# A change to a kernel

A Trainium2 kernel in Tile. Each change is traced through the code before it is run; then its result is given, and at the end why.

## The inputs

From the reference program:

~~~python
D_MODEL = 1024
BATCH = 1
SEQ = 256
DEPTH = 2
HEAD_DIM = 64
GROUP_HEADS = 4
GROUP_WIDTH = GROUP_HEADS * HEAD_DIM
N_GROUPS = 4
D_MIX = N_GROUPS * GROUP_WIDTH
NSA_HEADS = GROUP_HEADS
GDN_HEADS = GROUP_HEADS
MLSTM_HEADS = GROUP_HEADS
CMP_STRIDE = 16
CMP_BLOCK = 2 * CMP_STRIDE
CMP_HIDDEN = 256
SLC_BLOCK = 64
N_SLC = 16
N_LOCAL_SLC = 2
WINDOW = 512
Q_BLOCK = 128
FORCE = 1e6
N_BUCKETS = 32
MAX_DISTANCE = 128
SC_WIDTH = 3
GDN_CONV = 4
GDN_CHUNK = 64
MLSTM_CHUNK = 64
D_FF = 2816
N_SUBLAYERS = 3
EPS = 1e-6
D_IN = sum(s for _, s in IN_LAYOUT)
kernel_name = "hymba_style_nsa_conv_gdn_mlstm_macaron"
~~~

The reference program's inputs, by name, type and shape:

~~~text
x: float32 [1, 256, 1024]
c: float32 [1, 1024]
ada_w: float32 [2, 1024, 9216]
ada_b: float32 [2, 9216]
norm_g: float32 [2, 3, 1024]
ffn1_w13: float32 [2, 1024, 5632]
ffn1_w2: float32 [2, 2816, 1024]
ffn2_w13: float32 [2, 1024, 5632]
ffn2_w2: float32 [2, 2816, 1024]
w_in: float32 [2, 1024, 3484]
b_in: float32 [2, 3484]
q_norm_g: float32 [2, 64]
k_norm_g: float32 [2, 64]
cmp_pos: float32 [2, 32, 64]
cmp_k_w1: float32 [2, 2048, 256]
cmp_k_w2: float32 [2, 256, 64]
cmp_v_w1: float32 [2, 2048, 256]
cmp_v_w2: float32 [2, 256, 64]
t5_table: float32 [32, 4]
sc_conv_w: float32 [2, 3, 256]
gdn_conv_w: float32 [2, 4, 768]
gdn_A_log: float32 [2, 4]
gdn_dt_bias: float32 [2, 4]
gdn_norm_g: float32 [2, 64]
mlstm_f_bias: float32 [2, 4]
mlstm_norm_g: float32 [2, 64]
mix_norm_g: float32 [2, 2, 256]
w_out: float32 [2, 1024, 1024]
~~~

## The kernel

This version passes the check below. Parts that the changes do not touch are left out, as marked.

~~~python
import math
from contextlib import ExitStack
import numpy as np
import concourse.bass as bass
import concourse.tile as tile
from concourse import mybir
from concourse._compat import with_exitstack
F32 = mybir.dt.float32
F32R = mybir.dt.float32r
AF = mybir.ActivationFunctionType
ALU = mybir.AluOpType
I32 = mybir.dt.int32
# ... lines 13 to 15 left out
D = 1024
T = 256
# ... lines 18 to 20 left out
KD = D // 128
# ... lines 22 to 37 left out
FEAT = [("k0", _half("c_k", 0)), ("k1", _half("c_k", 1)), ("q0", _half("c_q", 0)), ("q1", _half("c_q", 1)),
# ... lines 39 to 45 left out
FIDX = {n: i for i, (n, _) in enumerate(FEAT)}
# ... lines 47 to 59 left out
ADA_ORDER = []
# ... lines 61 to 100 left out
def _layout(i):
# ... lines 102 to 105 left out
    a["xT"] = np.ascontiguousarray(f["x"][0].T.reshape(KD, 128, T).transpose(1, 0, 2))
    a["cb"] = np.ascontiguousarray(np.broadcast_to(f["c"].reshape(1, D), (128, D)))
    aw = f["ada_w"].transpose(0, 2, 1).reshape(L, 3, 3, 8, 128, D)
    order = np.array(ADA_ORDER)
    aw = aw[:, order[:, 0], order[:, 1], order[:, 2]]
    a["adaw"] = np.ascontiguousarray(aw)
    for n in ("ffn1", "ffn2"):
        w = np.empty((L, NF, 3, 128, 8, 128), np.float32)
        for l in range(L):
            for h in range(2):
                w[l, :, h] = f[n + "_w13"][l][:, h * FF:(h + 1) * FF].reshape(KD, 128, NF, 128).transpose(2, 1, 0, 3)
            w[l, :, 2] = f[n + "_w2"][l].reshape(NF, 128, 8, 128)
        a[n] = w.reshape(L, NF, 3, 128, 1024)
    wi = f["w_in"].reshape(L, KD, 128, -1).transpose(0, 2, 1, 3)
    a["winf"] = np.stack([wi[:, :, :, c].reshape(L, 128, 1024) for _, c in FEAT], 1)
# ... lines 121 to 131 left out
    for l in range(L):
        put(l, "norm", f["norm_g"][l].reshape(24, 128).T)
        put(l, "ada", f["ada_b"][l].reshape(3, 3, 8, 128)[order[:, 0], order[:, 1], order[:, 2]].T)
        put(l, "bin", np.stack([f["b_in"][l][c] for _, c in FEAT], 1))
# ... lines 136 to 156 left out
def trunk(ctx: ExitStack, tc: tile.TileContext, a: dict, out: bass.AP, dbg=None):
    nc = tc.nc
    sync = nc.sync
    class InOrder:
# ... lines 161 to 164 left out
        def __getattr__(self, name):
            f = getattr(self.engine, name)
            def call(*args, **kw):
                r = f(*args, **kw)
                if self.on and name != "dma_start":
                    if self.last is not None:
                        order(r, self.last)
# ... lines 172 to 175 left out
    const = ctx.enter_context(tc.tile_pool(name="const", bufs=1))
    wk = ctx.enter_context(tc.tile_pool(name="wk", bufs=1))
    pp = ctx.enter_context(tc.tile_pool(name="pp", bufs=1, space=PSUM))
    dp = ctx.enter_context(tc.tile_pool(name="dp", bufs=1, space=DRAM))
    BUFS = {"tc": 8, "tp": 8, "td": 4, "ta": 5, "tk": 2, "ty": 4, "smc": 12, "sma5": 1, "smd": 12, "sma": 10, "raw": 4,
            "wh": 3, "wl": 3, "bg": 3, "bx": 3, "gp": 2, "th": 5}
    PBUFS = {"ab": 2, "c": 3, "y": 3}
    def mm(o, lhsT, rhs, start=True, stop=True):
        return pe.matmul(o, lhsT, rhs, start=start, stop=stop, skip_group_check=True)
    tr = pe.transpose
    def P(name, tag):
        return pp.tile([128, 512], F32, tag=tag, bufs=PBUFS[tag], name=name)
    def TT(name, tag, dtype=F32):
        return wk.tile([128, 512], dtype, tag=tag, bufs=BUFS[tag], name=name)
    def SM(shape, name, tag, dtype=F32):
        return wk.tile(shape, dtype, tag=tag, bufs=BUFS[tag], name=name)
    def BG(name, tag="bg"):
        return wk.tile([128, 1024], F32, tag=tag, bufs=BUFS[tag], name=name)
    def split_into(hi, lo, x, eng=dve):
        act.copy(hi, x)
        eng.tensor_tensor(lo, x, hi.bitcast(F32), op=ALU.subtract)
        return hi, lo
    def split(x, shape, name, tags, eng=dve):
        hi = wk.tile(shape, F32R, tag=tags[0], bufs=BUFS[tags[0]], name=name + "h")
        lo = wk.tile(shape, F32R, tag=tags[1], bufs=BUFS[tags[1]], name=name + "l")
        return split_into(hi, lo, x, eng)
    def split_y(x, name):
        t = wk.tile([128, 2, 512], F32R, tag="ty", bufs=BUFS["ty"], name=name)
        return split_into(t[:, 0], t[:, 1], x)
    unit_no = [0]
    def raw_unit(src, n, name, tag="raw"):
        r = BG(name, tag)[:, :n]
        sync.dma_start(r, src)
        return r
    def unit(src, n, name, wide=False, eng=dve, tag="raw"):
        i = unit_no[0] = unit_no[0] + 1
        r = raw_unit(src, n, name, tag)
        return split(r, [128, n], name, ("bg", "bx") if wide and i % 2 else ("wh", "wl"), eng)
    def mm3(o, a_, b_, ca, cb, start, stop):
        mm(o, a_[0][ca], b_[0][cb], start=start, stop=False)
        mm(o, a_[0][ca], b_[1][cb], start=False, stop=False)
        mm(o, a_[1][ca], b_[0][cb], start=False, stop=stop)
    def ROW(name, dtype=F32):
        return wk.tile([4, T], dtype, tag="th", bufs=BUFS["th"], name=name)
    def F(name, tag):
        return wk.tile([128, T], F32, tag=tag, bufs=BUFS[tag], name=name)
    def order(inst, after):
        tc.add_manual_dep(inst.ins, after.ins.name,
                          mybir.DependencyInfo(mybir.DependencyClass.NoSync, mybir.DependencyReason.DATA),
                          reason="issue order")
    def dump(n, t):
        if dbg is not None and n in dbg:
            sync.dma_start(dbg[n], t)
    xT = const.tile([128, KD, T], F32, name="xT")
    hH = const.tile([128, KD, T], F32R, name="hH")
    hL = const.tile([128, KD, T], F32R, name="hL")
    hT = (hH, hL)
# ... lines 233 to 245 left out
    def load_par(l, after=None):
        PAR[l] = wk.tile([128, NPL - NP0], F32, tag="par", bufs=1, name=f"par{l}")
        if after is not None:
            order(dve.memset(PAR[l][:, 0:1], 0.0), after)
# ... lines 250 to 286 left out
    def ada_load(q, tag):
        if ada_next[0] < 72 * L:
            l, i = divmod(ada_next[0], 72)
            ada_next[0] += 1
            w = BG(f"aw{l}_{i}", tag)
            q.dma_start(w, a["adaw"][l, i])
            ada_ahead.append((w, l, i))
    def ada_use(after=None, each=False):
        if not ada_ahead:
            return
        w, l, i = ada_ahead.pop(0)
        r = dve.scalar_tensor_tensor(w, w, 1.0, cond, op0=ALU.mult, op1=ALU.mult, accum_out=mod[:, l, i:i + 1])
        if after is not None:
            order(r, after)
# ... lines 301 to 311 left out
    def ada_step(n=1, after=None, q=pool, each=False, tag="ty"):
        for _ in range(n):
            ada_load(q, tag)
            ada_use(after, each)
# ... lines 316 to 323 left out
    def late_loads(after):
        load_par(0, after)
        order(dve.memset(cst[:, 128:129], 0.0), after)
# ... lines 327 to 330 left out
        for i in range(2):
            oh.append(TT(f"oh{i}", "tc")[:33])
            order(pool.memset(oh[i][:, 0:1], 0.0), after)
            pool.dma_start(oh[i], a["onehot"][:, 512 * i:512 * i + 512])
    def late_table(after):
        act.copy(cstR, cst[:, 0:384])
        dve.tensor_copy(Vb[:, :, 64], C("blk"))
        for i in range(2):
# ... lines 339 to 341 left out
            act.copy(s[:4], p[:4])
# ... lines 343 to 345 left out
        for g in range(2):
            cf.append(TT(f"cf{g}", "tc")[:15].rearrange("p (h t) -> p h t", h=2))
            pool.dma_start(cf[g], bass.AP(tensor=tab.tensor, offset=tab.offset + 224 + 1024 * g, ap=[[2032, 15], [512, 2], [1, T]]))
            pool.dma_start(BT[:, 2 * g:2 * g + 2], bass.AP(tensor=tabr.tensor, offset=tabr.offset + 127 + 1024 * g, ap=[[2047, 128], [512, 2], [1, T]]))
    def late_bias(after):
# ... lines 351 to 360 left out
    def par_consts(after):
        for l in range(L):
            order(dve.tensor_copy(nA[:, l], PA(l, "alog")), after)
# ... lines 364 to 366 left out
    def rsq(x, name, tag):
        shape = list(x.shape)
        y, t, p = (SM(shape, f"{name}_{c}", tag) for c in "ytp")
# ... lines 370 to 399 left out
    def summed(k):
        pool.tensor_tensor(norm["sq"][0], norm["sq"][0], norm["sq"].pop(k), op=ALU.add)
    hF = []
    def hf32(k):
        return hF[k // 4][:, k % 4]
    def early_activations(l, s):
        hF[:] = [wk.tile([128, 4, T + 1], F32, tag="ty", bufs=BUFS["ty"], name=f"hF{l}{s}{i}") for i in range(2)]
    def scaled(l, s, k):
        act.activation(hf32(k)[:, :T], xT[:, k], AF.Copy, scale=modA[:, l, s, k:k + 1])
    def shifts(l, s, k0=0, k1=KD):
        for k in range(k0, k1, 4):
            n = min(k1, k + 4) - k
            act.copy(hF[k // 4][:, k % 4:k % 4 + n, T:T + 1], modS[:, l, s, k:k + n, None])
    def normed_f(l, k):
        act.activation(hf32(k)[:, :T], hs.pop(k), AF.Identity, bias=modS[:, l, 1, k:k + 1])
    def token_sums(l, s, one=ones[:, 0:1], tag="y"):
        ms = norm["ms"] = P(f"ms{l}{s}", tag)
        sqs = list(norm["sq"].values())
# ... lines 418 to 427 left out
    def token_kept():
        act.copy(rsS, norm["rs"])
    hs = {}
    def normed_x(l, s, k):
        hs[k] = F(f"h{k}", "td")
        r = dve.scalar_tensor_tensor(hs[k], xT[:, k], modA[:, l, s, k:k + 1], rsS, op0=ALU.mult, op1=ALU.mult)
        if "ada" in norm:
            order(r, norm.pop("ada"))
    def normed_hi(l, s, k):
        act.activation(hH[:, k, :T], hs[k], AF.Identity, bias=modS[:, l, s, k:k + 1])
    def normed_lo(l, s, k):
        dve.scalar_tensor_tensor(hL[:, k, :T], hs.pop(k), modS[:, l, s, k:k + 1], hH[:, k, :T].bitcast(F32),
                                 op0=ALU.add, op1=ALU.subtract)
    def normed(l, s):
        for k in range(KD):
# ... lines 443 to 446 left out
        normed_lo(l, s, KD - 2)
        normed_lo(l, s, KD - 1)
    def early_banks():
        return [P(f"e{i}", ("c", "c", "c", "ab", "ab", "y")[i])[:, :T + 1] for i in range(6)]
    def early_step(ps, ws, group, k):
        for i in group:
            mm(ps[i], ws[i][:, 128 * k:128 * k + 128], hf32(k), start=(k == 0), stop=(k == KD - 1))
    def grown(p, l, s, d):
        c = d % 2
        dve.scalar_tensor_tensor(xT[:, d], p[:, c * T:c * T + T], modG[:, l, s, d:d + 1], xT[:, d],
                                 op0=ALU.mult, op1=ALU.add)
    def finish(y, last, l, s, nxt):
        if nxt is not None:
            early_activations(*nxt)
            shifts(*nxt)
        for e in (pe, dve):
            e.switch(True)
        for i in range(4):
            last(i)
        for d in range(KD):
            grown(y[d // 2], l, s, d)
            if nxt is None:
                sync.dma_start(out[:, d], xT[:, d])
            else:
                scaled(*nxt, d)
                square(d)
                if d:
                    summed(d)
    TAIL, AHEAD, PRE = 1, 2, 3
    ROOT, SPREAD = 9, 14
    ALL = slice(None)
    ETAG = {(0, 0): "raw", (0, 1): "raw", (1, 0): "wh", (1, 1): "wl", (2, 0): "bg", (2, 1): "bx"}
    class Half:
# ... lines 480 to 491 stand in the diff
        def high(self, f, i):
            h = self.piece(f, i, 0)
            self.part[f, i] = self.part[f, i], h
            act.copy(h, self.part[f, i][0])
        def low(self, f, i, eng):
            r, h = self.part.pop((f, i))
            o = self.piece(f, i, 1)
            eng.tensor_tensor(o, r, h.bitcast(F32), op=ALU.subtract)
            self.W[f, i] = h, o
        def unit(self, f, parts=range(3), eng=dve, tag="raw"):
            if f < NF:
                for i in parts:
                    self.load(f, i, tag)
                    self.high(f, i)
                    self.low(f, i, eng)
        def early(self, blocks, k):
            if self.e is None:
                self.e = early_banks()
            early_step(self.e, {b: self.W[b // 2, b % 2] for b in blocks}, blocks, k)
        def shift(self, f, h):
            if h == 0:
                self.sh[f] = SM([128, 2], f"sh{f}", "smd")
            dve.tensor_copy(self.sh[f][:, h:h + 1], self.e[2 * f + h][:, T:])
        def rooted(self, f, h):
            if h == 0:
# ... lines 517 to 523 left out
        def gated_hi(self, f):
            self.G[f] = wk.tile([128, 2, T], F32R, tag="tp", bufs=BUFS["tp"], name=f"g{f}")
            act.copy(self.G[f][:, 0], self.sl[f][:, :T])
        def gated_lo(self, f):
            g = self.G[f]
            dve.tensor_tensor(g[:, 1], self.sl.pop(f)[:, :T], g[:, 0].bitcast(F32), op=ALU.subtract)
            self.G[f] = g[:, 0], g[:, 1]
        def up(self, f, p, half, k, start):
            mm3(p[:, half * T:half * T + T], self.W[f, half], hT, (ALL, slice(128 * k, 128 * k + 128)), (ALL, k), start, k == KD - 1)
        def gated(self, f, p):
            sl = self.sl[f] = F(f"sl{f}", "td")
            act.activation(sl, p[:, :T], AF.Silu)
            r = dve.tensor_mul(sl, sl, p[:, T:])
            self.gated_hi(f)
            self.gated_lo(f)
            return r
        def down(self, f, d):
            mm3(self.y[d // 2][:, (d % 2) * T:(d % 2) * T + T], self.W[f, 2], self.G[f], (ALL, slice(128 * d, 128 * d + 128)),
                (ALL, ALL), f == 0 and d % 2 == 0, f == NF - 1)
# ... lines 543 to 546 left out
        def start(self, first):
            l, s = self.l, self.s
            if first:
# ... lines 550 to 556 left out
                for j in range(KD):
# ... lines 558 to 564 left out
                for k in range(KD):
# ... lines 566 to 568 left out
                    if k + 1 < KD:
                        self.rooted_x(k + 1)
                    self.modulated(k)
                    for b in range(2 * PRE + 2):
                        w = self.W[b // 2, b % 2][k // 4]
                        mm(self.e[b // 2][:, (b % 2) * T:(b % 2) * T + T], w[:, 128 * (k % 4):128 * (k % 4) + 128], hf32(k)[:, :T],
                           start=(k == 0 and b % 2 == 0), stop=(k == KD - 1))
                    if k + 1 < KD:
                        ada_use(each=True)
                    dve.tensor_tensor(hL[:, k], hf32(k)[:, :T], hH[:, k].bitcast(F32), op=ALU.subtract)
                self.unit(self.pre, range(2))
            else:
                for k in range(KD):
# ... lines 582 to 594 left out
            for f in range(PRE + 1 if first else 0):
                self.gated(f, self.e[f])
            for f in range(0 if first else PRE):
# ... lines 598 to 605 left out
            for f in range(self.pre + first, self.pre + 2):
# ... lines 607 to 609 left out
        def first_loads(self):
            last = [None]
            def queued(o, i):
                r = sync.dma_start(o, i)
                if last[0] is not None:
                    order(r, last[0])
                last[0] = r
            for f in range(PRE + 1):
                for i in range(2):
                    if f < 2:
                        self.W[f, i] = [TT(f"we{f}_{i}{c}", "tc") for c in range(2)]
                    else:
                        w = BG(f"we{f}_{i}", ("wh", "wl", "bg", "bx")[2 * f + i - 4])
                        self.W[f, i] = [w[:, 0:512], w[:, 512:1024]]
            def weights(c):
                o = 256 * (c % 2)
                for f in range(PRE + 1):
                    for i in range(2):
                        queued(self.W[f, i][c // 2][:, o:o + 256], self.src[self.l, f, i][:, 256 * c:256 * c + 256])
            for j in range(2):
                queued(xT[:, 4 * j:4 * j + 4], a["xT"][:, 4 * j:4 * j + 4])
            for k in range(KD):
                for j in range(2):
                    w = BG(f"aw0_{ada_next[0]}", "raw")
                    queued(w, a["adaw"][0, ada_next[0]])
                    ada_ahead.append((w, 0, ada_next[0]))
                    ada_next[0] += 1
                if k in (0, 1, 3):
                    weights({0: 0, 1: 1, 3: 2}[k])
                if k == 4:
                    weights(3)
        def rooted_x(self, k):
            dve.tensor_mul(hf32(k)[:, :T], xT[:, k], rsS)
        def modulated(self, k):
            l, s = self.l, self.s
            act.activation(hf32(k)[:, :T], hf32(k)[:, :T], AF.Identity, bias=modS[:, l, s, k:k + 1], scale=modA[:, l, s, k:k + 1])
            act.copy(hH[:, k], hf32(k)[:, :T])
        def run(self, n_ada, first=False):
            FT = ("c", "ab", "c", "c") if first else ("c", "c", "ab", "c")
            done = 0
            for f in range(self.pre, NF):
                self.unit(f + AHEAD, range(2))
                self.unit(f + AHEAD, range(2, 3), pool)
                p = P(f"ab{f}", FT[f % 4])
# ... lines 654 to 660 stand in the diff
                    LATE[f](g)
                if f == self.pre:
                    self.y = [P(f"y{i}", "y" if i < 3 else "ab") for i in range(4)]
                while done < max(f - 1 - (f == self.pre), 0) and done < NF - TAIL:
                    for d in range(8):
                        self.down(done, d)
                    done += 1
            while done < NF - TAIL:
                for d in range(8):
                    self.down(done, d)
                done += 1
    def mixer(l, a1, a2):
        held = {}
        def bcol(n):
            i = FIDX[n]
            return PA(l, "bin")[:, i:i + 1]
        def hbcol(n):
# ... lines 678 to 698 stand in the diff
            return act.activation(o, i, AF.Identity, bias=bcol(n))
        def tanh_half(o, i, n):
            return act.activation(o, i, AF.Tanh, bias=hbcol(n), scale=0.5)
        def hf(t, u):
            return t[:, u * T:u * T + T]
        def v2(t):
            return t.rearrange("p (j t) -> p j t", j=2)
        def v4(t):
            return t.rearrange("p (h i) -> p h i", h=4)
        def hr(u):
            return slice(64 * u, 64 * u + 64)
        def v8(t):
            return t.rearrange("p (t h d) -> p t h d", t=2, h=4)
        def turn_back(nt, name, tag):
            p = P(name, tag)
            for t in range(2):
                for j in range(2):
                    tr(p[:, j * T + t * 128:j * T + t * 128 + 128], nt[:, t * T + j * 128:t * T + j * 128 + 128], ident)
            return p
        negb = negR[:, None, :].to_broadcast([128, 4, 128])
        idb = ident[:, None, :].to_broadcast([128, 4, 128])
        def mb(n, w=128):
            return C(n)[:, None, :].to_broadcast([128, 4, w])
        tok = kr = qr = DQ = DK = og = zb = zS = cs = bs = None
        ALL = slice(None)
        Y, wo = {}, {}
        def outp(p, g, d, u, start, stop):
            mm(p[:, (d % 2) * T:(d % 2) * T + T], wo[g][u][:, 128 * d:128 * d + 128], Y[g][:, u * T:u * T + T], start, stop)
            if d == KD - 1:
                used(f"wo{2 * g + u}")
        def placed_on(n, u, o):
            nonlocal tok, kr, qr, DQ, DK, og, zb, zS, cs, bs
            m = n + str(u)
            if n == "k":
                kr = TT("kr", "tp") if u == 0 else kr
                biased(hf(kr, u), o, ("ksw", "kvc")[u])
            elif n == "aq":
                qr = TT("qr", "tp") if u == 0 else qr
                biased(hf(qr, u), o, m)
            elif n == "dq":
                DQ = TT("DQ", "tp") if u == 0 else DQ
                biased(hf(DQ, u), o, m)
            elif n == "dk":
                DK = TT("DK", "tp") if u == 0 else DK
                dve.tensor_scalar(hf(DK, u), o, bcol(m), 0.125, op0=ALU.add, op1=ALU.mult)
            elif n == "o":
                og = TT("og", "tp") if u == 0 else og
                tanh_half(hf(og, u), o, m)
            elif n == "z":
                zb, zS = (TT("zb", "td"), TT("zS", "tp")) if u == 0 else (zb, zS)
                biased(hf(zb, u), o, m)
                tanh_half(hf(zS, u), o, m)
            elif n == "c":
                cs = TT("cs", "tp") if u == 0 else cs
                biased(hf(cs, u), o, m)
            elif n == "x":
                dve.scalar_tensor_tensor(upad[:, u, 2:], o, bcol(m), hf(cs, u), op0=ALU.add, op1=ALU.mult)
            elif n == "b":
                bs = TT("bs", "tp") if u == 0 else bs
                biased(hf(bs, u), o, m)
        def dense(name):
            banks = held["banks"]
            if name[0] == "W":
                g = int(name[1])
                wo[g] = take(f"wo{2 * g}", f"wo{2 * g + 1}")
                if g == WORD[0]:
                    for d in range(8):
                        for u in range(2):
                            outp(po[d // 2], g, d, u, u == 0 and d % 2 == 0, False)
                            yield
                    return
                for i in range(4):
                    p = banks[f"{name}.{i}"] = P(f"pw{g}{i}", "ab")
# ... lines 772 to 780 stand in the diff
                    for t in range(2):
                        banks[f"td{t}"] = P(f"p_td{t}", "ab")
                c = NTA + 256
                for t in range(2):
                    for k in range(2):
                        mm(banks[f"td{t}"][:, :c], hf32(2 * u + k)[:, t * 128:t * 128 + 128], w[:, k * c:k * c + c],
                           start=(u == 0 and k == 0), stop=(u == 3 and k == 1))
                        if t and k:
                            used(name)
                        yield
                return
            if u == 0:
                banks[n] = P("hid" if n == "h" else f"p_{name}", "ab")
            p = banks[n]
            if n == "h":
                s, q = divmod(u, 4)
# ... lines 797 to 808 stand in the diff
        held["banks"], going = {}, {}
        def step(name, n=1):
            if name not in going:
                going[name] = dense(name)
            for _ in range(n):
                next(going[name], None)
        def token_major(t):
            nonlocal tok
            if tok is None:
                tok = wk.tile([128, 2, NTA], F32, tag="tok", name="tok")
            dve.tensor_add(tok[:, t], held["banks"][f"td{t}"][:, :NTA], PA(l, "tokb"))
        def token_major_v(t):
            dve.tensor_add(dvaug[:, t, :, 0:64], held["banks"][f"td{t}"][:, NTA:NTA + 256].rearrange("p (h d) -> p h d", h=4),
                           PA(l, "dvb").rearrange("p (h d) -> p h d", h=4))
        def placed_on_all(n):
            p = held["banks"].pop(n)
            if n[0] == "W":
                i = int(n[-1])
                grown(p, l, 1, 2 * i)
                grown(p, l, 1, 2 * i + 1)
            elif n == "h":
                held["hidS"] = wk.tile([128, 512], F32, tag="hid", bufs=1, name="hidS")
                act.copy(held["hidS"], p)
            else:
                for u in range(2):
                    placed_on(n, u, hf(p, u))
        for i, n in enumerate(("gn", "mn")):
            dve.tensor_scalar(hgn[:, l, i:i + 1], PA(l, n), 0.5, None, op0=ALU.mult)
# ... lines 837 to 843 stand in the diff
            n = ("k0", "k1", "q0", "q1", "v0", "v1")[j]
            if j % 2 == 0:
                cvs[n[0]] = TT("cv" + n[0], "tc")
            o = hf(cvs[n[0]], j % 2)
            sh = held["sh" + n] = SM([128, 1], "sh" + n, "smd")
            dve.tensor_mul(o, pe6[j][:, :T], rsS)
            dve.tensor_add(sh, pe6[j][:, T:], bcol(n))
        def padded(n, u):
            conv_in(n, u, held[f"sh{n}{u}"], hf(cvs[n], u))
        sil, cvs = {}, {}
        KQ = BG("KQ").rearrange("p (j c t) -> p j c t", j=2, c=2)
        def conv_in(n, u, bias, src):
            if u == 0:
                held["gp" + n] = wk.tile([128, 2, 3 + T], F32, tag="gp", bufs=BUFS["gp"], name="gp" + n)
                pool.memset(held["gp" + n][:, :, 0:3], 0.0)
            act.activation(held["gp" + n][:, u, 3:], src, AF.Identity, bias=bias)
        def taps(n, u):
            j = 2 * "kqv".index(n) + u
            gp, o = held["gp" + n], hf(cvs[n], u)
            w = PA(l, "gconv")[:, 4 * j:4 * j + 4]
            dve.tensor_scalar(o, gp[:, u, 0:T], w[:, 0:1], None, op0=ALU.mult)
            for i in range(1, 4):
                dve.scalar_tensor_tensor(o, gp[:, u, i:i + T], w[:, i:i + 1], o, op0=ALU.mult, op1=ALU.add)
        def tanh_of(n):
            sil[n] = v2(TT("silv", "tc")) if n == "v" else KQ[:, :, "kq".index(n), :]
            act.activation(sil[n], v2(cvs[n]), AF.Tanh, scale=0.5)
        def silu(n):
            dve.scalar_tensor_tensor(sil[n], sil[n], 1.0, v2(cvs[n]), op0=ALU.add, op1=ALU.mult)
        AP0 = [BG(f"AP0{q}", "bx").rearrange("p (u c i) -> p u c i", u=2, c=2) for q in range(2)]
        AP1 = BG("AP1", "bx").rearrange("p (h c i) -> p h c i", h=4, c=2)
# ... lines 874 to 891 left out
        W0 = v4(BG("W0"))
        W1 = v4(TT("W1", "td"))
        As, Ti, Tt, Qs = [None, None], [None, None], [None, None], [None, None]
        def four(name, lhs, rhs, plus=False):
            p = P(name, "c")
            for h in range(4):
                s = slice(h * 128, h * 128 + 128)
# ... lines 899 to 930 left out
        def inv_u(t):
            p_at[t] = P(f"at{t}", "c")
# ... lines 933 to 935 left out
        def inv_w(t):
            if level[t] == 128:
                Tt[t] = TT(f"Tt{t}", "tc")
                act.copy(Tt[t], p_at[t])
            else:
                Tt[t] = wk.tile([128, 2, 3 + T], F32, tag="gp", bufs=BUFS["gp"], name=f"Tt{t}")[:, 0, :T]
                act.copy(Tt[t], p_at[t][:, :T])
# ... lines 943 to 950 left out
        def inv_n(t):
            Tn[t] = TT(f"T{t}", "tc")
            act.copy(ordered(Tn[t], level[t], 1), halves(Ti[t][:, T:], level[t]))
# ... lines 954 to 985 left out
        def biases(b, t, u):
            n = 128 * (t + 1)
            if u == 0:
                E = v4(TT(f"E{b}{t}", "ta")) if t == 0 else v4(BG(f"E{b}{t}", "raw"))
# ... lines 990 to 1006 left out
        def kept(b, t, s):
            pt = Pts[b, t, s] = TT(f"pt{b}{t}{s}", "ta")
            act.copy(pt, held["et", b, t, s])
# ... lines 1010 to 1016 left out
        def early(group, k):
            early_step(pe6, W6, group, k)
            if k == KD - 1:
# ... lines 1020 to 1025 left out
        a1.last(0)
        a1.last(1)
        shifts(l, 1)
        grown(a1.y[0], l, 0, 0)
        scaled(l, 1, 0)
        grown(a1.y[0], l, 0, 1)
        a1.last(2)
        a1.last(3)
        grown(a1.y[1], l, 0, 2)
        square(0)
        grown(a1.y[1], l, 0, 3)
        square(1)
        grown(a1.y[2], l, 0, 4)
# ... lines 1039 to 1046 left out
        grown(a1.y[2], l, 0, 5)
        square(5)
        grown(a1.y[3], l, 0, 6)
# ... lines 1050 to 1055 left out
        grown(a1.y[3], l, 0, 7)
# ... lines 1057 to 1095 left out
        undone(2)
        normed_x(l, 1, 3)
        normed_x(l, 1, 1)
        normed_f(l, 1)
        undone(3)
        normed_f(l, 3)
        normed_x(l, 1, 2)
        normed_f(l, 4)
        normed_x(l, 1, 5)
        normed_f(l, 2)
        normed_f(l, 5)
        normed_x(l, 1, 6)
        normed_f(l, 6)
        normed_x(l, 1, 7)
        normed_f(l, 7)
        step("aq0", 2)
        undone(4)
        step("aq0", 2)
        step("aq0", 4)
        step("aq1", 2)
        padded("q", 0)
        undone(0)
        undone(5)
        step("aq1", 5)
        padded("q", 1)
        taps("q", 1)
# ... lines 1122 to 1128 stand in the diff
        ada_use()
        ada_load(sync, "raw")
# ... lines 1131 to 1136 stand in the diff
        step("td3", 4)
        ada_use()
        ada_load(sync, "raw")
        token_major(0)
        token_major_v(0)
        token_major(1)
        step("ksw")
        z8 = SM([128, 2, 8], "z8", "smc")
        dve.tensor_add(z8, tok[:, :, 0:8], PA(l, "dtf")[:, None, :].to_broadcast([128, 2, 8]))
        dve.tensor_scalar(z8[:, :, 4:8], z8[:, :, 4:8], -1.0, None, op0=ALU.mult)
        ex = SM([128, 2, 24], "ex", "smc")
        dve.scalar_tensor_tensor(ex[:, :, 0:8], z8, -1.0, z8, op0=ALU.mult, op1=ALU.min)
        dve.tensor_scalar(ex[:, :, 8:24], tok[:, :, 8:24], -1.0, 60.0, op0=ALU.mult, op1=ALU.min)
        token_major_v(1)
        step("ksw", 7)
# ... lines 1152 to 1157 stand in the diff
        ada_use()
        ada_load(sync, "raw")
        act.activation(ex, ex, AF.Exp)
        step("kvc")
        lt = SM([128, 2, 8], "lt", "smc")
        dve.tensor_scalar(lt, ex[:, :, 0:8], 2.0, None, op0=ALU.add)
        dve.reciprocal(lt, lt)
        dve.tensor_mul(lt, ex[:, :, 0:8], lt)
        lq = SM([128, 2, 8], "lq", "smc")
        dve.tensor_mul(lq, lt, lt)
        lp = SM([128, 2, 8], "lp", "smc")
        dve.tensor_scalar(lp, lq, ATANH[-1], None, op0=ALU.mult)
        for n in ATANH[-2::-1]:
            dve.scalar_tensor_tensor(lp, lp, n, lq, op0=ALU.add, op1=ALU.mult)
        dve.scalar_tensor_tensor(lp, lp, 1.0, lt, op0=ALU.add, op1=ALU.mult)
        sp = SM([128, 2, 8], "sp", "smc")
        dve.tensor_scalar(sp, z8, 0.0, None, op0=ALU.max)
        dve.scalar_tensor_tensor(sp, lp, 2.0, sp, op0=ALU.mult, op1=ALU.add)
        gl = SM([128, 2, 4], "gl", "smc")
        dve.tensor_mul(gl, sp[:, :, 0:4], nA[:, l, None, :].to_broadcast([128, 2, 4]))
        glh = SM([128, 2, 4], "glh", "smc", F32R)
        gll = SM([128, 2, 4], "gll", "smc", F32R)
        padded("k", 1)
        step("kvc")
        step("dq0", 2)
        step("dq0", 5)
        ada_use()
        ada_load(sync, "raw")
# ... lines 1186 to 1190 left out
        act.copy(glh, gl)
# ... lines 1192 to 1200 left out
        ada_load(sync, "raw")
# ... lines 1202 to 1206 left out
        dve.tensor_tensor(na, bb, tok[:, :, 24:28], op=ALU.subtract)
        dve.tensor_tensor(aa, tok[:, :, 24:28], bb, op=ALU.subtract)
# ... lines 1209 to 1216 left out
        dve.tensor_tensor(gll, gl, glh.bitcast(F32), op=ALU.subtract)
# ... lines 1218 to 1228 left out
        def decays(t):
            for g in (glh, gll):
                ugt = TT(f"ug{t}", "tc", F32R)
                pool.tensor_tensor(v4(ugt), utb, g[:, t, :, None].bitcast(F32).to_broadcast([128, 4, 128]), op=ALU.mult)
                ug[t].append(ugt)
# ... lines 1234 to 1236 left out
        ada_load(sync, "raw")
# ... lines 1238 to 1256 left out
        seg0 = BG("seg0").rearrange("p (h i) -> p h i", h=4)
# ... lines 1258 to 1270 left out
        placed_on_all("dq")
# ... lines 1272 to 1288 left out
        ada_load(sync, "raw")
# ... lines 1290 to 1305 left out
        MV = wk.tile([128, 2, 16, 32], F32, tag="ty", bufs=BUFS["ty"], name="MV")
        pool.memset(MV[:, :, :, 16:], 0.0)
        for s in range(2):
            for u in range(2):
                src = kr[64 * s:64 * s + 64, T:T + 256].rearrange("p (n c) -> p n c", c=16)
                for q in range(2):
                    dve.tensor_copy(MV[64 * u:64 * u + 64, s, 8 * q:8 * q + 8, 0:15],
                                    src[:, q:q + 15, u::2].rearrange("p n c -> p c n"))
# ... lines 1314 to 1322 left out
        ada_load(sync, "raw")
        act.copy(nMs[0], negM)
        step("c1", 3)
        kr_()
        for b in range(2):
            act.copy(KB[hr(1 - b), b], KB[hr(b), b])
# ... lines 1329 to 1341 left out
        ada_load(sync, "raw")
# ... lines 1343 to 1346 left out
        ada_load(sync, "raw")
# ... lines 1348 to 1363 left out
        ada_load(sync, "raw")
        step("h0")
        biases(0, 1, 1)
        dve.tensor_tensor(nMs[1], negM, nMs[0].bitcast(F32), op=ALU.subtract)
# ... lines 1368 to 1375 left out
        mm(p_mw2, identR, negb, start=False)
# ... lines 1377 to 1390 left out
        dve.tensor_tensor(em, p_nm[:, 0:8].rearrange("p (t h) -> p t h", t=2), bb, op=ALU.subtract)
# ... lines 1392 to 1400 left out
        ada_load(sync, "raw")
# ... lines 1402 to 1433 left out
        def taps_b(u):
            w = PA(l, "sconv")[:, 3 * u:3 * u + 3]
            o = hf(cs, u)
# ... lines 1437 to 1442 left out
        ada_load(sync, "raw")
# ... lines 1444 to 1459 left out
        ada_load(sync, "raw")
# ... lines 1461 to 1471 left out
        placed_on_all("dk")
# ... lines 1473 to 1491 left out
        ada_load(sync, "raw")
# ... lines 1493 to 1516 left out
        ada_load(sync, "raw")
# ... lines 1518 to 1546 left out
        ada_load(sync, "raw")
# ... lines 1548 to 1553 left out
        yB = wk.tile([128, 512], F32, tag="ty", bufs=BUFS["ty"], name="yB")
        for u in range(2):
            dve.scalar_tensor_tensor(hf(yB, u), hf(cs, u), PA(l, "mixb")[:, u:u + 1], p_rb, op0=ALU.mult, op1=ALU.mult)
# ... lines 1557 to 1596 left out
        ada_load(sync, "raw")
# ... lines 1598 to 1632 left out
        ada_load(sync, "raw")
# ... lines 1634 to 1664 left out
        inv_r(0)
        step("W1")
        inv_w(0)
        inv_t(0)
        inv_n(1)
        inv_v(1)
        placed_on_all("o")
        kc = SM([128, 15], "kc", "sma")
        dve.tensor_copy(kc, p_kc[:, 0:15])
        ks = SM([128, 15], "ks", "sma")
        dve.tensor_mul(ks, kc, kc)
        dve.tensor_tensor(Vb[:, :, 0:64], p_kc[:, None, 64:128].to_broadcast([128, 4, 64]),
                          C("blk")[:, :, None].to_broadcast([128, 4, 64]), op=ALU.mult)
        p_mc = P("msc", "y")
        mm(p_mc[:15, 0:1], ks[0:64], ones[0:64, 0:1])
        turned(0, 0, 0)
        inv_q(1)
        xk = SM([15, 1], "xk", "sma")
        dve.tensor_scalar(xk, p_mc[:15, 0:1], 1.0 / 64, EPS, op0=ALU.mult, op1=ALU.add)
        rk = rsq(xk, "rk", "sma")
        step("W1")
        ada_use()
        dve.tensor_scalar(og, og, 1.0, hgn[:, l, 1:2], op0=ALU.add, op1=ALU.mult)
        inv_a(1)
        step("W1", 2)
        inv_v(0)
# ... lines 1691 to 1698 stand in the diff
        inv_r(1)
        step("W1")
        p_rc = P("rkc", "y")
        mm(p_rc[:, 0:15], rk.to_broadcast([15, 128]), ident[:15, 0:15])
        inv_u(1)
        for u in range(2):
            dve.scalar_tensor_tensor(kcb[hr(u), 15 * u:15 * u + 15], kc[hr(u)], gk[hr(u), l:l + 1], p_rc[hr(u), 0:15],
                                     op0=ALU.mult, op1=ALU.mult)
        step("z0", 2)
        inv_r(0)
        step("z0")
        inv_w(1)
        inv_t(1)
        step("z0", 2)
        ada_use()
        kept(0, 0, 0)
        inv_w(0)
        p_nd = turn_back(nd, "nDt", "y")
        step("z0")
        yD = wk.tile([128, 512], F32, tag="ty", bufs=BUFS["ty"], name="yD")
        dve.tensor_mul(yD, og, p_nd)
        dump("yD", yD)
        p_sc = P("sc", "y")
        for t in range(2):
            for q in range(2):
                c = 60 * t + 30 * q
# ... lines 1725 to 1734 left out
        dve.tensor_tensor(sc, sc, mx[:, :, :, None].to_broadcast([128, 2, 4, 15]), op=ALU.subtract)
# ... lines 1736 to 1761 left out
        act.copy(pcs, p_ec[:, :T])
# ... lines 1763 to 1767 left out
        act.copy(U[:, 0], p_u1[:, :T].rearrange("p (h d) -> p h d", h=4))
# ... lines 1769 to 1788 left out
        dve.tensor_tensor(vp[:, 1], vp[:, 1], p_r2[:, :T].rearrange("p (h d) -> p h d", h=4), op=ALU.subtract)
        gather(1, 0, held["pc", 1])
        yA = wk.tile([128, 512], F32, tag="ty", bufs=BUFS["ty"], name="yA")
# ... lines 1792 to 1799 left out
        act.copy(U[:, 1], p_u2[:, :T].rearrange("p (h d) -> p h d", h=4))
# ... lines 1801 to 1822 left out
        sqo = TT("sqo", "tc")
        act.activation(sqo, oC, AF.Square)
        xo = SM([128, 2, 4], "xo", "smc")
        dve.tensor_reduce(xo, v8(sqo), AX.X, ALU.add)
        dve.scalar_tensor_tensor(xo, xo, 1.0 / 64, xq2, op0=ALU.mult, op1=ALU.add)
        ro = rsq(xo, "ro", "smc")
        no = TT("no", "tc")
        dve.tensor_tensor(v8(no), v8(oC), ro[:, :, :, None].to_broadcast([128, 2, 4, 64]), op=ALU.mult)
        placed(1)
        dump("yA", yA)
        step("W3", 4)
        turned_y(0)
        p_oc = turn_back(no, "oCt", "c")
        placed(0)
        Y[0] = yA
        dve.scalar_tensor_tensor(zS, zS, 1.0, zb, op0=ALU.add, op1=ALU.mult)
        placed_on_all("W3.2")
        po = [P(f"po{i}", "y" if i < 3 else "ab") for i in range(4)]
        step("W0")
        yC = wk.tile([128, 512], F32, tag="ty", bufs=BUFS["ty"], name="yC")
        dve.scalar_tensor_tensor(yC, zS, hgn[:, l, 0:1], p_oc, op0=ALU.mult, op1=ALU.mult)
        dump("yC", yC)
        Y[2] = yC
        step("W0", 3)
        step("W0", 11)
        step("W0")
# ... lines 1849 to 1855 stand in the diff
                    outp(po[i], WORD[1], d, u, False, u == 1)
        early_activations(l, 2)
        last(0)
        shifts(l, 2)
        for d in range(KD):
            if d % 2 == 0 and d < 6:
                last(d // 2 + 1)
            grown(po[d // 2], l, 1, d)
            scaled(l, 2, d)
            square(d)
            if d:
                summed(d)
        for f, i in ((3, 0), (3, 1), (4, 0), (0, 2)):
            a2.load(f, i)
        for k in range(3):
            a2.early(range(4), k)
        token_sums(l, 2)
        token_root()
        a2.early(range(4), 3)
        for k in range(4):
            a2.early((4, 5), k)
            if k == 1:
                token_spread(l, 2)
                token_kept()
        for k in range(4, KD):
            a2.early(range(6), k)
        for k in range(KD):
# ... lines 1883 to 1886 left out
            if k in (1, 3):
                a2.high(3, k // 2)
        normed_lo(l, 2, KD - 1)
        a2.low(3, 0, dve)
        a2.low(3, 1, dve)
        a2.high(0, 2)
        a2.low(0, 2, pool)
        a2.load(4, 1)
        a2.load(1, 2)
        for f in range(PRE):
            a2.shift(f, 0)
            a2.rooted(f, 0)
            a2.shift(f, 1)
            a2.rooted(f, 1)
            a2.silu(f)
            if f:
                a2.gate(f - 1)
                a2.gated_hi(f - 1)
            if f == 1:
                a2.high(4, 0)
                a2.low(4, 0, pool)
            if f == 2:
                a2.gated_lo(0)
        a2.gate(2)
        a2.gated_hi(2)
        a2.gated_lo(1)
        a2.gated_lo(2)
        a2.high(4, 1)
        a2.low(4, 1, dve)
        a2.high(1, 2)
        a2.low(1, 2, pool)
        pe.switch(False)
        dve.switch(False)
        act.switch(False)
        pool.switch(False)
        for f in range(2, PRE + 2):
            a2.unit(f, range(2, 3))
# ... lines 1924 to 1935 stand in the diff
def kernel(**inputs):
    import concourse.bacc as _bacc
    from concourse.bass_utils import run_bass_kernel_spmd as _run
    host = _layout(inputs)
    nc = _bacc.Bacc("TRN2", target_bir_lowering=False, num_devices=1)
    arrays, aps = {}, {}
    for name, arr in host.items():
        arrays[f"in_{name}_dram"] = arr
        aps[name] = nc.dram_tensor(f"in_{name}_dram", arr.shape, mybir.dt.from_np(arr.dtype), kind="ExternalInput").ap()
    out = nc.dram_tensor("out_0_dram", (128, KD, T), F32, kind="ExternalOutput").ap()
    with tile.TileContext(nc) as tc:
        trunk(tc, aps, out)
    r = _run(nc, [arrays], core_ids=[0])
    got = np.asarray(r.results[0]["out_0_dram"])
    return np.ascontiguousarray(got.transpose(1, 0, 2).reshape(D, T).T.reshape(1, T, D))
~~~

## The check

Each version is built for the chip and then run in the instruction-level simulator with its race detector on. The run must end, and the outputs must be finite and agree with the reference within bounds. A version can fail by a data race, a semaphore race, a deadlock, NaN or inf, wrong values, a read of memory that it has not written, or a refusal by the build. The simulator fills memory that was never written with NaN and refuses most reads of bytes that still belong to an earlier tile. Tile gives a tile its slot at its first write; tiles of one tag take their slots in the order in which the code first writes them, while other ready work may be reordered; a deadlock over slots is found when the kernel is built.

## Change 1, to the kernel above

~~~diff
--- before.py
+++ after.py
@@ -480,12 +480,17 @@
         def __init__(self, l, s, src):
             self.l, self.s, self.src = l, s, src
             self.W, self.G, self.sl, self.sh, self.part = {}, {}, {}, {}, {}
-            self.e = None
+            self.e, self.at = None, {}
             self.pre = PRE + (l == 0 and s == 0)
         def load(self, f, i, tag="raw"):
             self.part[f, i] = raw_unit(self.src[self.l, f, i], 1024, f"w{f}_{i}", tag)
-        def whole(self, f, i, tag):
-            self.W[f, i] = raw_unit(self.src[self.l, f, i], 1024, f"we{f}_{i}", tag)
+        def whole(self, f, i, tag, here=False, after=None):
+            w = self.W[f, i] = BG(f"we{f}_{i}", tag)
+            if here or after is not None:
+                r = dve.memset(w[:, 0:1], 0.0)
+                if after is not None:
+                    order(r, after)
+            sync.dma_start(w, self.src[self.l, f, i])
         def piece(self, f, i, j):
             t = ("bg", "bx") if (f + i) % 2 else ("wh", "wl")
             return wk.tile([128, 1024], F32R, tag=t[j], bufs=BUFS[t[j]], name=f"w{f}_{i}" + "hl"[j])
@@ -654,7 +659,7 @@
                 for half in range(2):
                     for k in range(KD):
                         self.up(f, p, half, k, start=(k == 0))
-                g = self.gated(f, p)
+                g = self.at[f] = self.gated(f, p)
                 i, m = f - self.pre - 1, NF - 5 - self.pre
                 ada_step(n_ada * (i + 1) // m - n_ada * i // m if 0 <= i < m else 0, g, sync if first else pool)
                 if first and f in LATE:
@@ -678,21 +683,51 @@
             i = FIDX[n]
             return hb[:, l, i:i + 1]
         WORD = (0, 2)
-        ready, live = {}, {}
         units = ["k0", "k1", "q0", "q1", "v0", "v1", "aq0", "aq1", "td0", "td1", "td2", "td3", "ksw", "kvc", "dq0", "dq1",
                  "b0", "b1", "c0", "c1", "x0", "x1", "h0", "h1", "dk0", "dk1", "h2", "h3", "h4", "o0", "h5", "h6", "h7", "o1",
                  "wo2", "wo3", "z0", "z1", "wo6", "wo7", "wo0", "wo1", "wo4", "wo5"]
+        split_units = [n for n in units if n[:-1] in ("dq", "b", "c", "x", "dk", "o", "z")]
+        ready, live, firsts = {}, {}, {}
+        CAP = {"raw": 4, "wh": 3, "wl": 3, "bg": 1, "bx": 1}
+        def free(tag):
+            return CAP[tag] - list(live.values()).count(tag)
         def load(tag):
             n = units.pop(0)
             i, d = n[:-1], n[-1]
             src, w = {"td": ("wtd", 2 * (NTA + 256)), "h": ("cw1", 1024), "wo": ("wout", 1024)}.get(i, ("winf", 1024))
-            ready[n] = raw_unit(a[src][l, FIDX[n] if src == "winf" else int(d)], w, "w" + n, tag)
+            src = a[src][l, FIDX[n] if src == "winf" else int(d)]
+            ready[n] = raw_unit(src, w, "w" + n, tag)
             live[n] = tag
         def used(n):
-            tag = live.pop(n)
-            if units and not (tag in ("bg", "bx") or list(live.values()).count(tag) >= CAP[tag]):
-                load(tag)
-        CAP = {"raw": 4, "wh": 3, "wl": 3}
+            if n in firsts:
+                live.pop(n + "h")
+                live.pop(n + "l")
+                firsts.pop(n)
+            else:
+                live.pop(n)
+            more()
+        def space():
+            return sum(max(free(t), 0) for t in ("wl", "wh", "raw"))
+        def slot():
+            return next(t for t in ("wl", "raw", "wh") if free(t) > 0)
+        def more():
+            while units and space() > (2 if split_units and len(firsts) < 2 else 0):
+                load(slot())
+        def ahead():
+            if split_units and split_units[0] in ready and len(firsts) < 2 and space() > 1:
+                n = split_units.pop(0)
+                r, both = ready[n], []
+                for c in "hl":
+                    tag = live[n + c] = slot()
+                    both.append(wk.tile([128, 1024], F32R, tag=tag, bufs=BUFS[tag], name=f"w{n}{c}"))
+                firsts[n] = ready[n] = both
+                act.copy(both[0], r)
+                pool.tensor_tensor(both[1], r, both[0].bitcast(F32), op=ALU.subtract)
+                live.pop(n)
+                more()
+        def both(k):
+            act.copy(hH[:, k], hf32(k)[:, :T])
+            dve.tensor_tensor(hL[:, k], hf32(k)[:, :T], hH[:, k].bitcast(F32), op=ALU.subtract)
         def take(*names):
             return [ready.pop(n) for n in names]
         def biased(o, i, n):
@@ -772,9 +807,13 @@
                     for d in (2 * i, 2 * i + 1):
                         for u in range(2):
                             outp(p, g, d, u, u == 0, u == 1)
+                            if u and d in (2, 6):
+                                ahead()
                             yield
                 return
             w, = take(name)
+            if name in split_units:
+                split_units.remove(name)
             n, u = {"ksw": ("k", 0), "kvc": ("k", 1)}.get(name) or (name[:-1], int(name[-1]))
             if n == "td":
                 if u == 0:
@@ -797,12 +836,19 @@
                 for c in range(4):
                     mm(p[32 * c:32 * c + 32, T * s:T * s + T], held["MV"][:, s, 4 * q + c], w[:, c * 256:c * 256 + 256],
                        start=(u == 0), stop=(q == 3))
+                    if c == 1:
+                        ahead()
                     if c == 3:
                         used(name)
                     yield
             else:
                 for k in range(KD):
-                    mm(hf(p, u), w[:, 128 * k:128 * k + 128], hf32(k)[:, :T], start=(k == 0), stop=(k == KD - 1))
+                    if isinstance(w, list):
+                        mm3(hf(p, u), w, hT, (ALL, slice(128 * k, 128 * k + 128)), (ALL, k), k == 0, k == KD - 1)
+                    else:
+                        mm(hf(p, u), w[:, 128 * k:128 * k + 128], hf32(k)[:, :T], start=(k == 0), stop=(k == KD - 1))
+                    if k == 2:
+                        ahead()
                     if k == KD - 1:
                         used(name)
                     yield
@@ -837,7 +883,7 @@
         early_activations(l, 1)
         for tag in ("raw", "raw", "raw", "raw", "wh", "wl", "wh", "wl", "bg", "bx", "wh", "wl"):
             load(tag)
-        CAP["raw"] = 0
+        CAP["raw"] = 1
         pe6, W6 = early_banks(), {}
         z = po = None
         def undone(j):
@@ -1122,7 +1168,6 @@
         step("aq1")
         placed_on_all("aq")
         ada_load(sync, "raw")
-        ada_load(sync, "raw")
         step("td0", 4)
         undone(1)
         step("td1")
@@ -1131,6 +1176,8 @@
         taps("q", 0)
         padded("k", 0)
         step("td1", 3)
+        for k in range(4):
+            both(k)
         step("td2")
         step("td2")
         step("td2", 2)
@@ -1152,6 +1199,8 @@
         ada_use()
         ada_load(sync, "raw")
         tanh_of("q")
+        for k in range(4, KD):
+            both(k)
         step("kvc", 2)
         taps("k", 0)
         step("kvc", 4)
@@ -1691,8 +1740,8 @@
         placed_on_all("W1.2")
         step("W1")
         attended(1, 1)
-        a2.whole(0, 0, "bg")
-        a2.whole(0, 1, "bg")
+        a2.whole(0, 0, "bg", True)
+        a2.whole(0, 1, "bg", True)
         inv_u(0)
         inv_a(0)
         inv_q(0)
@@ -1849,7 +1898,7 @@
         placed_on_all("W3.3")
         wo[WORD[1]] = take(f"wo{2 * WORD[1]}", f"wo{2 * WORD[1] + 1}")
         for f, i, t in ((1, 0, "wh"), (1, 1, "bx"), (2, 0, "bx"), (2, 1, "wl")):
-            a2.whole(f, i, t)
+            a2.whole(f, i, t, True)
         def last(i):
             for d in (2 * i, 2 * i + 1):
                 for u in range(2):
@@ -1924,12 +1973,13 @@
     for l in range(L):
         if l:
             load_par(l)
-        a1, a2 = Half(l, 0, a["ffn1"]), Half(l, 2, a["ffn2"])
+        a1 = Half(l, 0, a["ffn1"])
         if l:
             for (f, i), t in ETAG.items():
-                a1.whole(f, i, t)
+                a1.whole(f, i, t, after=a2.at[8])
+        a2 = Half(l, 2, a["ffn2"])
         a1.start(l == 0)
-        a1.run(28 if l == 0 else 20, first=(l == 0))
+        a1.run(29 if l == 0 else 21, first=(l == 0))
         mixer(l, a1, a2)
         a2.run(28 if l == 0 else 8)
         finish(a2.y, a2.last, l, 2, (1, 0) if l == 0 else None)
~~~

### Trace

1. Hunks in order.
- `Half.__init__` gains `at`. `whole` now calls `BG(...)`, optionally does `dve.memset(w[:, 0:1], 0.0)` with an order edge, then issues the DMA.
- `run` stores `self.at[f]`.
- The mixer's unit loader is rewritten: `CAP` of raw 4, wh 3, wl 3, bg 1, bx 1, plus `free`, `space`, `slot`, `more`, `ahead`, `both`, `split_units` and `firsts`.
- `dense` calls `ahead()` mid-unit, and uses `mm3` when `w` is a list.
- `CAP["raw"]` after the first twelve loads goes from 0 to 1.
- One `ada_load(sync, "raw")` is removed.
- `both(0..3)` is added before `td2`, and `both(4..7)` before `kvc`; they write hH and hL.
- Six `a2.whole` calls get `here=True`. For the second layer, `a1.whole` gets `after=a2.at[8]`.
- The `a1.run` counts go from 28/20 to 29/21.

2. Do the adaln columns still add up? The code needs 72 × 2 = 144 loads. Before: 16 + 28 + N + 28 + 20 + N + 8 = 100 + 2N, so N = 22 mixer loads. The printed mixer lines show 21, so one load would sit in a left-out range. After: 16 + 29 + 21 + 28 + 21 + 21 + 8 = 144. By the end of the first mixer the count is 66 both ways, so `modA`/`modS` for the third sublayer see the same columns. An extra `ada_use` on an empty list returns at `if not ada_ahead: return`. The sum holds.

3. Loader by hand. First loads: k0,k1,q0,q1 in raw; v0 wh, v1 wl, aq0 wh, aq1 wl, td0 bg, td1 bx, td2 wh, td3 wl. With raw capped at 1, using k1 gives space 1, v0 gives 2, v1 gives 3, so `more` loads ksw into wl. After aq0, space is 3 and kvc goes to raw (wl holds aq1, td3, ksw). After aq1, dq0 goes to wl. td0 and td1 free bg/bx, which `space` does not count. After td2, dq1 goes to wh; after td3, b0 goes to wl. Every unit is in `ready` before its `take`.

4. First conversion, at k = 2 of ksw: `split_units[0]` is dq0, which is ready; `firsts` is empty; space is 2 (both wh). dq0h and dq0l go to wh, making wh = dq1, dq0h, dq0l. No tag exceeds `BUFS`. Then dq0 leaves wl; space is 1 and nothing loads. ksw ends: space 2. At k = 2 of kvc, dq1 converts into two wl slots; `firsts` is 2, the threshold falls to 0, and b1 loads into wh, the slot dq1 left. kvc ends and c0 goes to raw. Can `act.copy(both[0], r)` wait on a reader traced later? A slot counted free has had all its unit readers traced already, because `used` follows the last matmul, and `live.pop(n)` comes after both reads of `r`.

5. Can the threshold starve a `take`? With fewer than two entries in `firsts`, at least 7 − 2 = 5 slots are live. One split entry uses two and leaves three plain units. With two entries, four slots are split and three are plain. For `W1` after o1 the next names are wo2, wo3, z0: present. For W3 beside z1: wo6, wo7, wo0. Once `split_units` is empty all slots fill. The exact interleaving of the h steps is left out; the printed order follows the list.

6. Raw slots: 4. One adaln tile is now outstanding instead of two, and one unit slot is added; the `E{b}1` tiles keep two. The total is the same. Other raw tiles in omitted lines cannot be counted.

7. Are hH and hL written before `mm3` reads them? The first list unit is dq0, stepped after `kvc`. `both(0..3)` precedes td2 and `both(4..7)` precedes `step("kvc", 2)`. Each reads `hf32(k)[:, :T]`, completed by `normed_f` up to k = 7 before `step("aq0", 2)`. The function `both` is only shadowed inside `ahead`, locally. The next writers, `normed_hi(l, 2, k)`, come after z1; Tile orders them by access history.

8. Operands: `both[0]`/`both[1]` are F32R SBUF tiles; `pool.tensor_tensor` touches SBUF only, as `low` with pool does. hi·hi + hi·lo + lo·hi is the FFN's scheme, so precision is fine. In PSUM, `mm3` passes start only on its first matmul of k = 0. For u = 1 that clears the bank's bits over the whole 2 KiB, but the u = 0 half is finished. The Trainium skill's PSUM page says that only bits are cleared, not data, so the first half survives.

9. `ahead` uses wl, raw, wh in turn; the name `n + "h"` gives "dq0h", which cannot collide with h0..h7. `used` pops both names and `firsts`.

10. The new memsets. `a2.at[8]`: layer 0's a2 runs f = 3..21, so the key exists, and the new `a2` is made after the six wholes. The edge points back to an earlier DVE instruction. `finish` has turned dve's in-order mode on, so these memsets queue behind `grown`; the slots they need are released by a2's units, whose last readers are traced earlier. No cycle.

11. `a2.whole(0, 0, "bg", True)` and `(0, 1)`: previously only the sync DMA waited for a bg slot; now DVE may wait, possibly in strict order. bg has 3 slots: KQ, W0, seg0 are printed users. Two must be free without a later DVE instruction. By this point p_nd is about to be turned from `nd`, so W0's mLSTM weights look spent, and seg0's decays feed matrices already being inverted. KQ may stay live and still leaves two. The last readers are in left-out lines, so this is not proved.

12. Later pins: wh holds at most wo4/wo5 and one whole fits; wl likewise needs one of three. bx needs two of three after AP0 and AP1. Then pieces (3,1) and (0,2) need two more wh and wl each, after `last` has released wo. That makes three each, within `BUFS`. A memset followed by a DMA over the same column is an overlap that Tile tracks.

13. SBUF size is unchanged: no tag grows in count or size.

14. Weighing: no printed line gives a certain fault. The riskiest new access is the DVE memset into bg in mid-mixer, where a slot cycle would show at build as a deadlock; three slots against one plausibly live KQ closes it as far as printed lines go. The raw slot balance is second, closed by the removed `ada_load`. The forecast is a pass.

Verdict before the run: it passes the check (chance of passing: 68 in 100).

### Result

The version passed the check. It also gave the right result on a Trainium2 chip.

## Why change 1 passed

A near version read memory that it had not written, or went out of bounds:

~~~text
RuntimeError: Attempt to read data for sbuf tensor modS_88 (id: 23) accessed memory that's uninitialized
~~~

From that version to this one:

~~~diff
--- before.py
+++ after.py
@@ -1980,5 +1980,5 @@
         a2 = Half(l, 2, a["ffn2"])
         a1.start(l == 0)
-        a1.run(28 if l == 0 else 20, first=(l == 0))
+        a1.run(29 if l == 0 else 21, first=(l == 0))
         mixer(l, a1, a2)
         a2.run(28 if l == 0 else 8)
~~~

The easiest place to break was the adaln budget. The mixer loses one `ada_load(sync, "raw")`, and each load supplies one column of the `72 * L` = 144. Before the change: 16 from `first_loads`, then 28 + 22 + 28 + 20 + 22 + 8, in all 144. Now `a1.run(29 if l == 0 else 21, first=(l == 0))` gives 16 + 29 + 21 + 28 + 21 + 21 + 8 = 144. After the first mixer both stand at 66.

The near version kept 28 and 20: 65 after the first mixer and 142 in all. A missing load leaves `ada_use` with nothing to pop (`if not ada_ahead: return`), so that column of `mod` is not produced in time. The message names `modS_88` as uninitialized, and only this line differs, so it restores the needed columns. The rule is in the code: `mod` columns must be loaded and used before the reads of `modS`. The lines that derive `modS` and fill `ADA_ORDER` are left out, so the printed code does not settle which read stopped (`shifts`, `normed_f` or another).

The new split path also holds: `both(k)` fills hH and hL before dq0, the first possible list unit.

The trace in hindsight. The forecast was right. Step 2 decided it: the totals 144 and 66 recount correctly and cover the line that the near version lacked. One statement there is false: "The printed mixer lines show 21, so one load would sit in a left-out range". The printed lines of the earlier kernel, diff context included, show 22 calls, so the 144 rests on printed lines. Steps 11 and 12 rested on left-out last readers of bg and on a guess at the occupants of wh; the pass settles that the build found no slot deadlock there. It also settles step 6's doubt about unseen raw tiles, as far as that goes.

To carry over. When a prefetch call is removed from one phase of a kernel that consumes a fixed number of columns, recount the loads both in total and at each phase that reads the result, diff context lines included.
